# A change to a kernel

A Trainium2 kernel in raw Bass. Each change is traced through the code before it is run; then its result is given, and at the end why.

## The inputs

From the reference program:

~~~python
D_MODEL = 2048
BATCH = 1
SEQ = 512
DEPTH = 1
D_MIX = D_MODEL
SGU_WIDTH = D_MIX // 4
SGU_HEADS = 4
SGU_HEAD_DIM = SGU_WIDTH // SGU_HEADS
SGU_CHUNK = 128
CONV_CH = D_MIX // 4
CONV_K = 31
ATTN_WIDTH = D_MIX // 2
ATTN_HEADS = 8
ATTN_HEAD_DIM = ATTN_WIDTH // ATTN_HEADS
DILATED_CONFIGS = ((128, 1), (512, 4), (2048, 16))
QBLK = 128
D_IN = 2 * SGU_WIDTH + 2 * CONV_CH + 3 * ATTN_WIDTH
IN_SPLITS = (SGU_WIDTH, 2 * SGU_WIDTH, 2 * SGU_WIDTH + CONV_CH, 2 * SGU_WIDTH + 2 * CONV_CH,
             2 * SGU_WIDTH + 2 * CONV_CH + ATTN_WIDTH, 2 * SGU_WIDTH + 2 * CONV_CH + 2 * ATTN_WIDTH)
N_GROUPS = 4
EXPERTS_PER_GROUP = 8
N_EXPERTS = N_GROUPS * EXPERTS_PER_GROUP
TOP_K = 2
D_EXPERT = D_MODEL // 4
MOE_BLK = 128
EPS = 1e-6
kernel_name = "hymba_gmlp_conformer_dilated_attn_hmoe"
_drawn_inputs = setup_inputs
def setup_inputs(seed: int = 0) -> dict:
    key = jax.random.key(seed)
    ks = jax.random.split(key, 24)
    f32 = jnp.float32
    def nrm(k, shape, scale):
        return jax.random.normal(k, shape, f32) * scale
    return {
        "x": nrm(ks[0], (BATCH, SEQ, D_MODEL), 1.0),
        "norm1": 1.0 + nrm(ks[1], (DEPTH, D_MODEL), 0.02),
        "w_in": nrm(ks[2], (DEPTH, D_MODEL, D_IN), D_MODEL ** -0.5),
        "sgu_norm": 1.0 + nrm(ks[3], (DEPTH, SGU_WIDTH), 0.02),
        "sgu_w": nrm(ks[4], (DEPTH, SGU_HEADS, SGU_CHUNK, SGU_CHUNK), SGU_CHUNK ** -0.5),
        "sgu_b": 1.0 + nrm(ks[5], (DEPTH, SGU_HEADS, SGU_CHUNK), 0.02),
        "conv_w": nrm(ks[6], (DEPTH, CONV_K, CONV_CH), CONV_K ** -0.5),
        "conv_b": nrm(ks[7], (DEPTH, CONV_CH), 0.02),
        "conv_ln_g": 1.0 + nrm(ks[8], (DEPTH, CONV_CH), 0.02),
        "conv_ln_b": nrm(ks[9], (DEPTH, CONV_CH), 0.02),
        "q_norm": 1.0 + nrm(ks[10], (DEPTH, ATTN_HEAD_DIM), 0.02),
        "k_norm": 1.0 + nrm(ks[11], (DEPTH, ATTN_HEAD_DIM), 0.02),
        "out_norm": 1.0 + nrm(ks[12], (DEPTH, D_MIX), 0.02),
        "w_out": nrm(ks[13], (DEPTH, D_MIX, D_MODEL), D_MIX ** -0.5),
        "norm2": 1.0 + nrm(ks[14], (DEPTH, D_MODEL), 0.02),
        "w_router_group": nrm(ks[15], (DEPTH, D_MODEL, N_GROUPS), D_MODEL ** -0.5),
        "b_router_group": nrm(ks[16], (DEPTH, N_GROUPS), 0.01),
        "w_router_expert": nrm(ks[17], (DEPTH, D_MODEL, N_EXPERTS), D_MODEL ** -0.5),
        "b_router_expert": nrm(ks[18], (DEPTH, N_EXPERTS), 0.01),
        "w_expert_gate": nrm(ks[19], (DEPTH, N_EXPERTS, D_MODEL, D_EXPERT), D_MODEL ** -0.5),
        "w_expert_up": nrm(ks[20], (DEPTH, N_EXPERTS, D_MODEL, D_EXPERT), D_MODEL ** -0.5),
        "w_expert_down": nrm(ks[21], (DEPTH, N_EXPERTS, D_EXPERT, D_MODEL), D_EXPERT ** -0.5),
    }
def setup_inputs(seed=0):
    import zlib
    import numpy as np
    out = dict(_drawn_inputs(seed))
    spreads = {}
    factors = {'sgu_norm': 8.0,
     'sgu_b': 7.81,
     'conv_ln_g': 4.082,
     'conv_ln_b': 4.059,
     'q_norm': 2.871,
     'k_norm': 3.54,
     'norm2': 2.877,
     'b_router_group': 8.0,
     'b_router_expert': 6.132}
    for name, (base, spread) in spreads.items():
        noise = np.random.default_rng([zlib.crc32(name.encode()), seed]).standard_normal(out[name].shape)
        drawn = base * np.exp(spread * noise) if base else spread * noise
        out[name] = __import__('jax').numpy.asarray(drawn.astype(out[name].dtype))
    for name, factor in factors.items():
        out[name] = (out[name] * factor).astype(out[name].dtype)
    return out
~~~

## The kernel

This version passes the check below. Parts that the changes do not touch are left out, as marked.

~~~python
import math
from contextlib import ExitStack
import numpy as np
import concourse.bass as bass
from concourse import mybir
F32 = mybir.dt.float32
I32 = mybir.dt.int32
F32R = mybir.dt.float32r
ALU = mybir.AluOpType
ACT = mybir.ActivationFunctionType
AX = mybir.AxisListType.X
P = 128
T = 512
D = 2048
TT = T // P
KT = D // P
W = 512
CH = 2048
HC = CH // 2
QS = 32
H = 8
TAPS = 31
E = 32
EG = 8
NG = E // EG
FE = 512
FT = FE // P
TB = 64
NBLK = E + 2 * T // TB
NT = NBLK + 1
RC = 64
EC = 12
EPS = 1e-6
SCALE = P ** -0.5
OFF = -1.0e30
GONE = -3.0e38
NOWHERE = 1 << 20
BIG = 64.0
C_ID, C_ONE, C_LOW, C_TRI, C_BAND = 0, 128, 256, 384, 512
C_GI = C_BAND + W
C_EI = C_GI + TT * NG
C_EG = C_EI + TT * E
C_P = C_EG + TT * E
C_HALF = C_P + 1
C_TH = C_HALF + 1
C_SLOT = C_TH + T // TB - 1
C_BLK = C_SLOT + P
C_PAIR = C_BLK + NT
C_FOLD = C_PAIR + 2 * TT
NC_CONST = C_FOLD + 36
K_CW, K_LG, K_LB, K_OB = 0, 128, 132, 136
K_Q, K_K, K_SB = 140, 141, 142
K_N2, K_N2R = 146, 162
NC_COLS = 178
R_SGU, R_OA = 0, 512
Q_V, Q_B, Q_A, Q_QK, Q_O, QUADS = 0, 2, 4, 6, 10, 14
class Chain:
    def __init__(self, eng, sem, base=0):
        self.eng, self.sem, self.base, self.n = eng, sem, base, 0
    def add(self, ins):
        ins.then_inc(self.sem, 1)
        self.n += 1
    def wait(self):
        self.eng.wait_ge(self.sem, self.base + self.n)
    def link(self, ins):
        self.add(ins)
        self.wait()
def build(nc, x, consts, cols, rows_a, row_c, row_n1, rbias, sgu_wt, w_stream, w_rt,
          w_gate, w_up, w_down, out):
    with ExitStack() as ctx:
        def sb(name, shape, dt=F32):
            return ctx.enter_context(nc.sbuf_tensor(name, shape, dt))
        def sem(name):
            return ctx.enter_context(nc.semaphore(name))
        y_dram = nc.dram_tensor("y_rows", [4 * T, D // 2], F32, kind="Internal").ap()
        def shared(*shapes):
            with ExitStack() as place:
                return [place.enter_context(nc.sbuf_tensor(name, shape, dt)) for name, shape, dt in shapes]
# ... lines 79 to 85 left out
        mixT = sb("mixT", [P, KT, T])
        cst = sb("cst", [P, NC_CONST])
        col = sb("col", [P, NC_COLS])
        rowa = sb("rowa", [P, 2 * W])
        sguw = sb("sguw", [P, 4, P])
        ss = sb("ss", [P, 16])
        rs = sb("rs", [P, 16])
        nmax = sb("nmax", [P, TT])
        pmax = sb("pmax", [P, TT])
        den = sb("den", [P, 2 * TT])
        rden = sb("rden", [P, TT])
        cwj = sb("cwj", [P, 32])
        eps = sb("eps", [P, 1])
        dest_i = sb("dest_i", [P, 2, TT], I32)
        gates = sb("gates", [P, 2, TT])
        sched = sb("sched", [1, P + 1], I32)
        tab_row = sb("tab_row", [P, NT], I32)
        tab_rs = sb("tab_rs", [P, NT])
        slot_i = sb("slot_i", [P, 2, TT], I32)
        blk_i = sb("blk_i", [P, 2, TT], I32)
        ss_h = sb("ss_h", [P, TT, 4])
        idx_row = sb("idx_row", [2 * TB, 1], I32)
        ident = cst[:, C_ID:C_ID + P]
        ones = cst[:, C_ONE:C_ONE + P]
        low = cst[:, C_LOW:C_LOW + P]
        def rows_by_tile(ap):
            return ap.rearrange("(t p) n -> p t n", p=P)
        def slot(c):
            return arena[:, c * CH:(c + 1) * CH]
        w_hi = [w_parts[:, i * HC:(i + 1) * HC] for i in range(2)]
        w_lo = [w_parts[:, CH + i * HC:CH + (i + 1) * HC] for i in range(2)]
        x_rows = mixT[:, :, :].rearrange("p k t -> p (k t)").rearrange("p (t n) -> p t n", t=TT)
        def hn_parts(k):
            return hn_high[:, k, :], hn_low[:, k, :]
        def mix_parts(k):
            home = mix_ab if k < 8 else mix_c
            return home[:, k % 8, :], home[:, 8 + k % 8, :]
        mix_c = hn_high
        def low_part(eng, low, x, high):
            return eng.tensor_tensor(low, x, high.bitcast(F32), ALU.subtract)
        vt = arena[:, 4 * CH:6 * CH].rearrange("p (t n) -> p t n", t=TT)
        tmp = arena[:, 6 * CH:12 * CH]
        n1row = tmp[:, 0:2048]
        hn = [tmp[:, 2048:4096], tmp[:, 4096:6144]]
        x_sq = tmp[:, 6144:8192]
        u_sb = tmp[:, 0:2048].rearrange("p (t n) -> p t n", t=TT)
        va = tmp[:, 2048:4096].rearrange("p (t n) -> p t n", t=TT)
        BB = 6144
        sig = tmp[:, BB:BB + 512]
        ZW = W + 32
        z = [tmp[:, BB + 512 + ZW * i:BB + 512 + ZW * (i + 1)] for i in range(2)]
        sqb = tmp[:, BB:BB + 2048].rearrange("p (j n) -> p j n", j=4)
        cbuf = tmp[:, BB + 2112:BB + 4160].rearrange("p (j n) -> p j n", j=4)
        mu = tmp[:, BB + 4160:BB + 4672]
        rb = tmp[:, BB + 4672:BB + 5184]
        yc = tmp[:, 0:4096].rearrange("p (t n) -> p t n", t=TT)
        qT = [tmp[:, 4096 + 1024 * i:4608 + 1024 * i] for i in range(2)]
        kT = [tmp[:, 4608 + 1024 * i:5120 + 1024 * i] for i in range(2)]
        sqq, sqk = tmp[:, 6144:6656], tmp[:, 6656:7168]
        rqk = [tmp[:, 7168:7680], tmp[:, 10752:11264]]
        sp_ = [tmp[:, 7680 + 512 * i:8192 + 512 * i] for i in range(2)]
        pT = [tmp[:, 8704 + 512 * i:9216 + 512 * i] for i in range(2)]
        rowc = tmp[:, 9728:10752]
        wrt = tmp[:, 4 * CH:4 * CH + KT * RC].rearrange("p (k n) -> p k n", n=RC)
        rbr = tmp[:, 4 * CH + 1024:4 * CH + 1024 + TT * 36].rearrange("p (t n) -> p t n", t=TT)
        h_sq = tmp[:, 4 * CH + 1200:4 * CH + 1712]
        hT_all = arena[:, 4 * CH:8 * CH].rearrange("p (k n) -> p k n", k=KT)
        junk_a = mixT[:, 8:12, :]
        junk_c = hnT[:, 0:8, :].rearrange("p (t k) n -> p t (k n)", t=TT)
        rt = hnT[:, :, :].rearrange("p k t -> p (k t)")
        logitT = rt[:, 6144:6144 + T]
        place = rt[:, R_DEST:R_DEST + 2 * TT].rearrange("p (k t) -> p k t", k=2)
        oh_slot = rt[:, 2048:2048 + 2 * TT * P].rearrange("p (i n) -> p i n", n=P)
        oh_blk, oh_pair, oh_rs = (rt[:, 3072 + 512 * i:3072 + 512 * i + 2 * TT * NT]
                                  .rearrange("p (i n) -> p i n", n=NT) for i in range(3))
        blk = mixT[:, :, :].rearrange("p k t -> p (k t)")
        xg = blk[:, 0:D // 2]
        at_slot = blk[:, D // 2:D // 2 + 2 * TT * TB].rearrange("p (i n) -> p i n", n=TB)
        picks = blk[:, D // 2 + 512:D // 2 + 512 + TT * TB].rearrange("p (t n) -> p t n", t=TT)
        ysb = blk[:, D:D + 2 * W]
        gu = blk[:, D + 2 * W:D + 3 * W]
        xgT = blk[:, 2 * D:2 * D + KT * TB]
        sg, hT = (blk[:, 5120 + i * FT * TB:5120 + (i + 1) * FT * TB] for i in range(2))
        yrow = [[slot(2 * t + k) for k in range(2)] for t in range(TT)]
        bank = [ctx.enter_context(nc.psum_tensor(f"bank{i}", [P, W], F32)) for i in range(8)]
        acc, pat = bank[0:4], bank[4:8]
        z_bank = pat[0:3] + acc[2:3]
        u_bank = acc[0:2] + pat[1:3]
        cacc = pat[0][:, :]
        guT = bank[1][:, :].rearrange("p (f n) -> p f n", f=FT)
        eps_set = sem("eps_set")
        x_in = [sem(f"x_in{t}") for t in range(TT)]
        const_in = sem("const_in")
        ident_in = sem("ident_in")
        n1_in = sem("n1_in")
        rowc_in = sem("rowc_in")
        n2_in = sem("n2_in")
        w_in_slot = [sem(f"w_in_slot{c}") for c in range(2)]
        w_hi_ready = sem("w_hi_ready")
        w_lo_ready = sem("w_lo_ready")
        lo_evac = sem("lo_evac")
        dve_own = sem("dve_own")
        hn_ready = sem("hn_ready")
        turned = sem("turned")
        act_evac = sem("act_evac")
        proj_steps = sem("proj_steps")
        z_ready = sem("z_ready")
        sig_ready = sem("sig_ready")
        conv_own = sem("conv_own")
        conv_done = sem("conv_done")
        b_sum = sem("b_sum")
        b_cent = sem("b_cent")
        b_norm = sem("b_norm")
        b_sq = sem("b_sq")
        b_silu = sem("b_silu")
        b_mixed = sem("b_mixed")
        sguw_ready = sem("sguw_ready")
        va_normed = sem("va_normed")
        spatial = sem("spatial")
        ya_ready = sem("ya_ready")
        qk_sq = sem("qk_sq")
        qk_sum = sem("qk_sum")
        qkT_ready = sem("qkT_ready")
        qk_root = sem("qk_root")
        r_own = sem("r_own")
        stat_ready = sem("stat_ready")
        root_done = sem("root_done")
        s_ready = sem("s_ready")
        s_max = sem("s_max")
        s_masked = sem("s_masked")
        p_ready = sem("p_ready")
        p_turned = sem("p_turned")
        pT_ready = sem("pT_ready")
        pv_done = sem("pv_done")
        rden_ready = sem("rden_ready")
        o_done = sem("o_done")
        yc_ready = sem("yc_ready")
        h_added = sem("h_added")
        h_sq_done = sem("h_sq_done")
# ... lines 225 to 232 left out
        sched_col = sem("sched_col")
        sched_row = sem("sched_row")
        sched_ready = sem("sched_ready")
        onehots = sem("onehots")
        tabs_made = sem("tabs_made")
        tabs_ready = sem("tabs_ready")
        e_in_slot = [sem(f"e_in_slot{c}") for c in range(EC)]
        e_used = sem("e_used")
# ... lines 241 to 243 left out
        xg_made = sem("xg_made")
        xg_evac = sem("xg_evac")
        idx_r_ready = sem("idx_r_ready")
        xg_turned = sem("xg_turned")
# ... lines 248 to 259 left out
        CR_Z, CR_QK, CR_S, CR_PT, CR_O = 2, 2, 4, 4, 1
        CR_E, CR_GU, CR_GT, CR_SG, CR_H, CR_Y, CR_YS = EC, 1, 1, 1, 1, 1, 16
        EV_V = 16
        EV_U = EV_V + 8
        EV_A = EV_U + 8
        EV_C = EV_A + 4
        EV_R = EV_C + 8
        EV_END = EV_R + 16
        counts = {}
        def wait_alone(eng, *waits):
            for i in range(len(waits)):
                if (eng, i) not in counts:
                    counts[eng, i] = eng.alloc_register(f"count{i}")
                eng.reg_mov(counts[eng, i], waits[i][1])
            eng.wait_ge(const_in, 16 * 3)
            for i, (s, _) in enumerate(waits):
                eng.wait_ge(s, counts[eng, i])
        block = ctx.enter_context(nc.Block())
        @block.sync
        def _(sp):
            sp.dma_start(x_rows[:, 0, :], x[0:P, :]).then_inc(x_in[0], 16)
            sp.dma_start(n1row, row_n1).then_inc(n1_in, 16)
            sp.dma_start(cst[:, :], consts).then_inc(ident_in, 16)
            for t in range(1, TT):
                sp.dma_start(x_rows[:, t, :], x[t * P:(t + 1) * P, :]).then_inc(x_in[t], 16)
# ... lines 285 to 289 left out
            def stream(q, c):
                src = w_stream[4 * q + c] if isinstance(q, int) else \
                    w_stream[bass.ds(q * 4 + c, 1)].rearrange("o p n -> (o p) n")
                wait_alone(sp, (w_lo_ready, q * 16 + (4 * c - 4)))
                sp.dma_start(slot(c % 2), src).then_inc(w_in_slot[c % 2], 16)
# ... lines 295 to 307 left out
            def expert(c, e):
                if c < 8:
                    m = w_gate if c % 2 == 0 else w_up
                    k = (c // 2) * 4
                    return m[e].rearrange("o (p k) n -> (o p) k n", k=KT)[:, k:k + 4, :]
                return w_down[e].rearrange("o (f p) n -> f (o p) n", p=P)[c - 8]
            def dst(c):
                return slot(c).rearrange("p (k n) -> p k n", k=4) if c < 8 else slot(c)
            def first_expert(*chunks):
                for c in chunks:
                    sp.dma_start(dst(c), expert(c, slice(0, 1))).then_inc(e_in_slot[c], 16)
# ... lines 319 to 327 left out
            first_expert(10)
            sp.wait_ge(sched_ready, 1)
            nb = sp.value_load(sched[0:1, P:P + 1], min_val=E, max_val=NBLK)
            with sp.Fori(1, nb) as b:
                e = sp.value_load(sched[0:1, bass.ds(b, 1)], min_val=0, max_val=E - 1)
                before = sp.value_load(sched[0:1, bass.ds(b - 1, 1)], min_val=0, max_val=E - 1)
                for c in range(EC):
                    wait_alone(sp, (e_used, b * EC + (c + 1)))
# ... lines 336 to 348 left out
        def _(pool):
# ... lines 350 to 358 left out
            pool.dma_start(idx_row[0:1, :].bitcast(F32), x[0:1, 0:1]).then_inc(y_stored, CR_YS)
            pool.wait_ge(sched_ready, 1)
            nb = pool.value_load(sched[0:1, P:P + 1], min_val=E, max_val=NBLK)
            with pool.Fori(0, nb) as b:
                wait_alone(pool, (idx_r_ready, b + 1), (y_evac_a, b + (CR_Y + 1)),
# ... lines 364 to 368 left out
        def _(pe):
            def turn(dst_bank, col0, src, idn, rows, last=None):
                m = pe.transpose(dst_bank[0:rows, col0:col0 + src.shape[0]], src, idn)
                if last is not None:
                    m.then_inc(last, 1)
            pe.wait_ge(ident_in, 16)
            for t in range(TT):
                pe.wait_ge(hn_ready, t + 1)
                for q in range(4):
# ... lines 378 to 380 left out
                    for i in range(4):
                        k = q * 4 + i
                        turn(bank[f % 8], i * P, hn[t % 2][:, k * P:(k + 1) * P], ident, P,
                             turned if i == 3 else None)
            pe.wait_ge(lo_evac, 16)
            def three(bank_, a, b, first, last):
                pe.matmul(bank_, a[0], b[0], start=first, stop=False)
                pe.matmul(bank_, a[1], b[0], start=False, stop=False)
                return pe.matmul(bank_, a[0], b[1], start=False, stop=last)
            def half_split(q, h):
                pe.wait_ge(w_lo_ready, q * 16 + (2 * h + 2))
            def tokens_step(h, j, parts, banks=acc):
                for i in range(2):
                    k = 2 * h + i
                    m = three(banks[j][:, :], [a[:, j * P:(j + 1) * P] for a in parts(k)],
                              [w[h % 2][:, i * W:(i + 1) * W] for w in (w_hi, w_lo)], k == 0, k == KT - 1)
                m.then_inc(proj_steps, 1)
            def half_tokens(h, q, parts, free, banks=acc):
                half_split(q, h)
                for j in range(TT):
                    if h == 0:
                        free(j)
                    tokens_step(h, j, parts, banks)
            def tile_step(c, k, q):
                h = 2 * c + k // 8
                if k % 8 == 0:
                    half_split(q, h)
                m = three(acc[c][:, :], [w[h % 2][:, (k % 8) * P:(k % 8 + 1) * P] for w in (w_hi, w_lo)],
                          hn_parts(k), k == 0, k == KT - 1)
                if k % 2 == 1:
                    m.then_inc(proj_steps, 1)
# ... lines 412 to 425 left out
            def free_va(j):
                if j < 2:
                    pe.wait_ge(act_evac, EV_U + 1 + j)
                else:
                    pe.wait_ge(z_ready, CR_Z + 4)
# ... lines 431 to 441 left out
            def proj_head(h, q, c0, lo, hi):
                for s in range(lo, hi):
                    w, k = divmod(s, KT)
                    if k == 0:
                        if w == 0:
                            pe.wait_ge(qkT_ready, h * 2 + (CR_QK - 2))
                    tile_step(c0 + w, k, q)
# ... lines 449 to 464 left out
            for n in range(TT):
# ... lines 466 to 468 left out
                for i in range(4):
                    turn(pat[n], i * P, u_sb[:, n, i * P:(i + 1) * P], ident, P, turned if i == 3 else None)
            pe.wait_ge(lo_evac, 20)
            def norm_sums(g):
                pe.wait_ge(s_masked, g * 4 + CR_S)
                for w, sq in enumerate((sqq, sqk)):
                    pe.wait_ge(qk_sq, g * 2 + (w + 1))
                    pe.matmul(pat[w][:, :], ones, sq, start=True, stop=True).then_inc(qk_sum, 1)
            def scores(g, par, qi):
                if qi == 0:
                    pe.wait_ge(qkT_ready, g * 2 + (CR_QK + 2))
                if qi >= 2:
                    pe.wait_ge(s_masked, g * 4 + (CR_S + qi - 1))
                n = (qi + 1) * P
                pe.matmul(pat[qi % 2][:, 0:n], qT[par][:, qi * P:n], kT[par][:, 0:n],
                          start=True, stop=True).then_inc(s_ready, 1)
            def turn_p(g, qi):
                pe.wait_ge(p_ready, g * 4 + (qi + 1))
                pe.wait_ge(pT_ready, g * 4 + (CR_PT + qi))
                for j in range(qi + 1):
                    turn(pat[2], j * P, sp_[qi % 2][:, j * P:(j + 1) * P], ident, P,
                         p_turned if j == qi else None)
            def pv(g, qi):
                pe.wait_ge(pT_ready, g * 4 + (CR_PT + qi + 1))
                if qi == 0:
                    pe.wait_ge(o_done, g + CR_O)
                for j in range(qi + 1):
                    v_head = vt[:, j, bass.ds(g * P, P)] if not isinstance(g, int) else vt[:, j, g * P:(g + 1) * P]
                    m = pe.matmul(pat[3][:, qi * P:(qi + 1) * P], pT[qi % 2][:, j * P:(j + 1) * P], v_head,
                                  start=(j == 0), stop=(j == qi))
                m.then_inc(pv_done, 1)
            def attention_part(g, par, s):
                if s == 0:
                    norm_sums(g)
                if 1 <= s <= 4:
                    scores(g, par, s - 1)
                if 2 <= s <= 5:
                    turn_p(g, s - 2)
                if 3 <= s <= 6:
                    pv(g, s - 3)
            CUTS = [0, 2, 14, 18, 22, 25, 28, 32]
# ... lines 510 to 519 left out
            ATT = ((0,), (), (1,), (2,), (3,), (4,), (5,), (6,))
# ... lines 521 to 533 left out
            for n in range(TT):
                pe.wait_ge(yc_ready, n + 1)
                for w in range(2):
                    f = 2 * n + w
                    if f >= 4:
                        pe.wait_ge(lo_evac, 20 + f - 3)
                    if f < 4:
                        pe.wait_ge(o_done, CR_O + H)
                    for i in range(4):
                        turn(pat[f % 4], i * P, yc[:, n, (4 * w + i) * P:(4 * w + i + 1) * P], ident, P,
                             turned if i == 3 else None)
            pe.wait_ge(lo_evac, 28)
            for h in range(4, 8):
                half_tokens(h, Q_O, mix_parts, None)
            def group_added(g):
                return lambda j: pe.wait_ge(h_added, g * 4 + (j - 3))
            with pe.Fori(1, 3) as g:
                for h in range(8):
                    half_tokens(h, g + Q_O, mix_parts, group_added(g))
            def turn_h(g, banks):
                for t in range(TT):
                    pe.wait_ge(h_added, 4 * g + t + 1)
                    pe.wait_ge(act_evac, EV_R + (4 * (g - 1) + t + 1 if g else 0))
                    for i in range(4):
                        k = 4 * g + i
                        turn(banks[t], i * P, xh[:, t, k * P:(k + 1) * P], ident, P, turned if i == 3 else None)
            for h in range(8):
                half_tokens(h, QUADS - 1, mix_parts, group_added(3))
                if h in (1, 3, 5):
                    turn_h(h // 2, pat)
            def router(k_lo, k_hi):
                for k in range(k_lo, k_hi):
                    m = pe.matmul(pat[3][(k % 2) * RC:(k % 2 + 1) * RC, :], wrt[:, k, :], hT_all[:, k, :],
                                  start=(k < 2), stop=(k >= KT - 2))
                return m
            pe.wait_ge(act_evac, EV_R + 12)
            pe.wait_ge(wrt_scaled, 1)
            router(0, 12)
            turn_h(3, pat[0:3] + acc[0:1])
            pe.wait_ge(act_evac, EV_R + 16)
            router(12, KT).then_inc(logits, 1)
            pe.wait_ge(logitT_ready, 1)
            for t in range(TT):
                m = pe.matmul(bank[1][:, t * 36:(t + 1) * 36], logitT[:, t * P:(t + 1) * P],
                              cst[:, C_FOLD:C_FOLD + 36], start=True, stop=True)
            m.then_inc(folded, 1)
            pgu, pguT, px, py, pxg = bank[0], bank[1], bank[2:4], bank[4:6], bank[6:8]
            def x_block(k):
                at = (k % 8 * 2 + k // 8) * TB
                return xgT[:, at:at + TB]
            def pick_rows(n):
                for t in range(TT):
                    for w in range(2):
                        k = 4 * n + 8 * w
                        m = pe.matmul(pxg[n][w * TB:(w + 1) * TB, :].rearrange("s (k p) -> s k p", p=P), picks[:, t, :],
                                      xh[:, t, :].rearrange("t (p k) -> t k p", k=KT)[:, k:k + 4, :],
                                      start=(t == 0), stop=(t == TT - 1))
                m.then_inc(xg_made, 1)
            def turn_rows(n):
                for i in range(4):
                    turn(px[n], i * P, xg[:, (4 * n + i) * P:(4 * n + i + 1) * P], ident, P,
                         xg_turned if i == 3 else None)
            pe.wait_ge(picked, 1)
            taken = rt[:, 0:TT * E]
            pe.matmul(bank[2][:, 0:TT * E], low, taken, start=True, stop=True)
            pe.matmul(bank[2][:, TT * E:2 * TT * E], ones, taken, start=True, stop=True).then_inc(ranked, 1)
            pe.wait_ge(sched_col, 1)
            pe.transpose(bank[3][0:1, 0:P], ss[:, 15:16], ident).then_inc(sched_row, 1)
            pe.wait_ge(picks_ready, 1)
            for n in range(2):
                pick_rows(n)
            for n, vals in enumerate((oh_pair, oh_rs)):
                pe.wait_ge(onehots, n + 1)
                for i in range(2 * TT):
                    m = pe.matmul(bank[4 + n][:, 0:NT], oh_slot[:, i, :], vals[:, i, :],
                                  start=(i == 0), stop=(i == 2 * TT - 1))
                m.then_inc(tabs_made, 1)
            pe.sem_inc(e_used, CR_E)
            pe.wait_ge(sched_ready, 1)
            nb = pe.value_load(sched[0:1, P:P + 1], min_val=E, max_val=NBLK)
            for n in range(2):
                pe.wait_ge(xg_evac, n + 1)
                turn_rows(n)
            with pe.Fori(0, nb) as b:
                pe.wait_ge(xgT_ready, b * 2 + 2)
                for c in range(4):
                    pe.wait_ge(e_in_slot[2 * c], b * 16 + 16)
                    pe.wait_ge(e_in_slot[2 * c + 1], b * 16 + 16)
                    if c == 0:
                        pe.wait_ge(gu_ready, b + CR_GU)
                    for i in range(4):
                        k = 4 * c + i
                        for w in range(2):
                            m = pe.matmul(pgu[w * TB:(w + 1) * TB, :], x_block(k),
                                          slot(2 * c + w)[:, i * FE:(i + 1) * FE], start=(k == 0), stop=(k == KT - 1))
                            if i == 3:
                                m.then_inc(e_used, 1)
                pe.wait_ge(gu_ready, b + (CR_GU + 1))
                for f in range(FT):
                    turn(pguT, f * P, gu[:, f * P:(f + 1) * P], ident, P, gu_turned if f == FT - 1 else None)
                pe.wait_ge(picks_ready, b + 2)
                pick_rows(0)
                pe.wait_ge(hT_ready, b + (CR_H + 1))
                pe.wait_ge(y_evac_a, b + CR_Y)
                pe.wait_ge(y_evac_v, b + CR_Y)
                for f in range(FT):
                    pe.wait_ge(e_in_slot[8 + f], b * 16 + 16)
                    for n, w in ((0, 0), (0, 1), (1, 0), (1, 1)):
                        m = pe.matmul(py[n][w * TB:(w + 1) * TB, :], hT[:, f * TB:(f + 1) * TB],
                                      slot(8 + f)[:, (2 * w + n) * W:(2 * w + n + 1) * W], start=(f == 0), stop=(f == FT - 1))
                    m.then_inc(e_used, 1)
                pick_rows(1)
                for n in range(2):
                    pe.wait_ge(xg_evac, b * 2 + (n + 3))
                    turn_rows(n)
        @block.scalar
        def _(act):
            def evac(dst, src):
                nc.scalar.activation(dst, src, ACT.Copy).then_inc(act_evac, 1)
            def root(dst, src, width):
                nc.scalar.activation(dst, src, ACT.Sqrt, bias=eps[:, 0:1], scale=1.0 / width).then_inc(root_done, 1)
            act.wait_ge(eps_set, 1)
            def high(dst, src):
                nc.scalar.activation(dst, src, ACT.Copy).then_inc(act_evac, 1)
            def split(q, h):
                q, h = q + h // 8, h % 8
                c = h // 2
                act.wait_ge(w_in_slot[c % 2], q * 32 + (16 * (c // 2) + 16))
                if not (isinstance(q, int) and 8 * q + h < 2):
                    late = 2 if isinstance(q, int) and q == Q_O and h in (2, 4) else 0
                    act.wait_ge(proj_steps, q * QS + (4 * h - 4 + late))
                nc.scalar.activation(w_hi[h % 2], slot(c % 2)[:, (h % 2) * HC:(h % 2 + 1) * HC],
                                     ACT.Copy).then_inc(w_hi_ready, 1)
            def x_stats(t):
                act.wait_ge(x_in[t], 16)
                nc.scalar.activation(x_sq, x_rows[:, t, :], ACT.Square, accum_out=ss[:, t:t + 1]).then_inc(stat_ready, 1)
                act.wait_ge(stat_ready, t + 1)
                root(rs[:, t:t + 1], ss[:, t:t + 1], D)
            x_stats(0)
            x_stats(1)
            for f in range(16):
                t, q = divmod(f, 4)
                act.wait_ge(turned, f + 1)
                high(hn_high[:, 4 * q:4 * q + 4, t * P:(t + 1) * P],
                     bank[f % 8][:, :].rearrange("p (k n) -> p k n", k=4))
                if q == 3 and t + 2 < TT:
                    x_stats(t + 2)
# ... lines 681 to 711 left out
            act.wait_ge(stat_ready, 8)
            root(rs[:, 4:8], ss[:, 4:8], W)
            split(Q_QK, 2)
            for j in range(4):
# ... lines 716 to 724 left out
            act.wait_ge(stat_ready, 12)
            root(rs[:, 8:12], ss[:, 8:12], W)
            split(Q_QK, 4)
            for n in range(TT):
                act.wait_ge(turned, 16 + n + 1)
                high(mix_ab[:, 0:4, n * P:(n + 1) * P], pat[n][:, :].rearrange("p (k n) -> p k n", k=4))
            def squares(h, q, c0):
                for w, sq in enumerate((sqq, sqk)):
                    act.wait_ge(proj_steps, q * QS + (8 * (c0 + w) + 8))
                    if not isinstance(h, int) or h > 0:
                        act.wait_ge(qk_sum, h * 2 + (w - 1))
                    nc.scalar.activation(sq, acc[c0 + w][:, :], ACT.Square).then_inc(qk_sq, 1)
            def qk_roots(g):
                for w in range(2):
                    act.wait_ge(qk_sum, g * 2 + (w + 1))
                    nc.scalar.activation(rqk[w], pat[w][:, :], ACT.Sqrt, bias=eps[:, 0:1], scale=1.0 / P)\
                        .then_inc(qk_root, 1)
# ... lines 742 to 773 left out
            act.wait_ge(stat_ready, 21)
            root(rs[:, 12:16], ss[:, 12:16], 2 * W)
            for n in range(TT):
                for w in range(2):
# ... lines 778 to 788 left out
            def h_turned(g, banks):
                for t in range(TT):
                    act.wait_ge(turned, 28 + 4 * g + t + 1)
                    evac(hT_all[:, 4 * g:4 * g + 4, t * P:(t + 1) * P],
                         banks[t][:, :].rearrange("p (k n) -> p k n", k=4))
# ... lines 794 to 798 left out
            act.wait_ge(stat_ready, 22)
            root(rs[:, 0:TT], ss[:, 0:TT], D)
            for n, (lo, hi) in enumerate(((R_EXG, R_EXG + TT * NG), (R_EX2, R_EX2 + TT))):
                act.wait_ge(exp_in, n + 1)
                nc.scalar.activation(rt[:, lo:hi], rt[:, lo:hi], ACT.Exp).then_inc(gate_exp, 1)
            py = bank[4:6]
            def xg_out(base, n):
                act.wait_ge(xg_turned, base)
                act.wait_ge(xg_made, base + (n + 1))
                nc.scalar.activation(xg[:, n * W:(n + 1) * W], bank[6 + n][:, :], ACT.Copy).then_inc(xg_evac, 1)
            act.wait_ge(xg_made, 1)
            nc.scalar.activation(xg[:, 0:W], bank[6][:, :], ACT.Copy).then_inc(xg_evac, 1)
            act.wait_ge(xg_made, 2)
            nc.scalar.activation(xg[:, W:2 * W], bank[7][:, :], ACT.Copy).then_inc(xg_evac, 1)
            act.sem_inc(sg_ready, CR_SG)
            act.sem_inc(y_evac_a, CR_Y)
            act.wait_ge(sched_ready, 1)
            nb = act.value_load(sched[0:1, P:P + 1], min_val=E, max_val=NBLK)
            with act.Fori(0, nb) as b:
                act.wait_ge(gu_turned, b + (CR_GT + 1))
# ... lines 819 to 827 left out
        def _(dve):
            own = Chain(dve, dve_own)
            roots = [0]
            def inverse(ap, root_number=None):
                roots[0] += 1
                dve.wait_ge(root_done, root_number or roots[0])
                own.link(nc.vector.reciprocal(ap, ap))
            def sum_sq(scratch, src, c):
                nc.vector.tensor_tensor_reduce(out=scratch, in0=src, in1=src, scale=1.0, scalar=0.0,
                                               op0=ALU.mult, op1=ALU.add, accum_out=ss[:, c:c + 1])\
                    .then_inc(stat_ready, 1)
            def low_turned(f, low, src, high):
                dve.wait_ge(act_evac, f)
                low_part(nc.vector, low, src[:, :].rearrange("p (k n) -> p k n", k=4), high).then_inc(lo_evac, 1)
            def low_x(t):
                for q in range(4):
                    at = (slice(None), slice(4 * q, 4 * q + 4), slice(t * P, (t + 1) * P))
                    low_turned(4 * t + q + 1, hn_low[at], bank[(4 * t + q) % 8], hn_high[at])
            dve.wait_ge(n1_in, 16)
            for t in range(TT):
# ... lines 848 to 856 left out
            for hh in range(4):
                m = nc.vector.tensor_tensor(sguw[:, hh, :], sguw[:, hh, :], cst[:, C_TRI:C_TRI + P], ALU.mult)
                if hh < 3:
                    own.add(m)
# ... lines 861 to 865 left out
            STEPS = TAPS
# ... lines 867 to 931 left out
            def qk_norm(g, c0):
                for w, dst in enumerate((qT[c0 // 2], kT[c0 // 2])):
                    dve.wait_ge(qk_root, g * 2 + (w + 1))
                    nc.vector.reciprocal(rqk[w], rqk[w]).then_inc(r_own, 1)
                    dve.wait_ge(r_own, g * 2 + (w + 1))
                    nc.vector.scalar_tensor_tensor(out=dst, in0=acc[c0 + w][:, :], scalar=col[:, K_Q + w:K_Q + w + 1],
                                                   in1=rqk[w], op0=ALU.mult, op1=ALU.mult).then_inc(qkT_ready, 1)
            def mask_max(g):
                for qi in range(TT):
# ... lines 941 to 944 left out
                    nc.vector.tensor_tensor_reduce(
                        out=sp_[qi % 2][:, 0:n], in0=pat[qi % 2][:, 0:n], in1=cst[:, C_BAND + T - n:C_BAND + T],
                        scale=1.0, scalar=-3.0e38, op0=ALU.add, op1=ALU.max, accum_out=pmax[:, qi:qi + 1])\
                        .then_inc(s_max, 1)
# ... lines 949 to 951 left out
            def rows_out(g):
                dve.wait_ge(p_ready, g * 4 + 4)
                nc.vector.reciprocal(rden[:, :], den[:, 0:TT]).then_inc(rden_ready, 1)
                dve.wait_ge(rden_ready, g + 1)
                dve.wait_ge(pv_done, g * 4 + 4)
                for qi in range(TT):
                    dst = yc[:, qi, g * P:(g + 1) * P] if isinstance(g, int) else yc[:, qi, bass.ds(g * P, P)]
                    m = nc.vector.tensor_scalar(dst, pat[3][:, qi * P:(qi + 1) * P], rden[:, qi:qi + 1], None, ALU.mult)
                m.then_inc(o_done, 1)
# ... lines 961 to 979 left out
            dve.wait_ge(stat_ready, 20)
            nc.vector.tensor_tensor(ss[:, 12:16], ss[:, 12:16], ss[:, 0:4], ALU.add).then_inc(stat_ready, 1)
            inverse(rs[:, 12:12 + TT])
            dve.wait_ge(rowc_in, 16)
# ... lines 984 to 1007 left out
            dve.wait_ge(h_sq_done, 4 * TT + 1)
            nc.vector.tensor_reduce(ss[:, 0:TT], ss_h[:, :, :], AX, ALU.add).then_inc(stat_ready, 1)
            def r3(o, n):
                return rt[:, o:o + TT * n].rearrange("p (t n) -> p t n", t=TT)
            def per_tile(ap, n):
                return ap.unsqueeze(2).to_broadcast([P, TT, n])
            taken, oh1, oh2 = r3(R_TAKEN, E), r3(R_OH1, E), r3(R_OH2, E)
            lg, le, eq, pos = r3(R_LG, 36), r3(R_LE, E), r3(R_EQ, E), r3(R_POS, E)
            exg, eqg = r3(R_EXG, NG), r3(R_EQG, NG)
            one = lambda i: rt[:, R_ONE + TT * i:R_ONE + TT * (i + 1)]
            gmax, gsum, gi, m1, i1, m2, i2, gg, g2r, den2, d1 = (one(i) for i in range(11))
            ex2 = rt[:, R_EX2:R_EX2 + TT]
            c3 = lambda o, n: cst[:, o:o + TT * n].rearrange("p (t n) -> p t n", t=TT)
            v = nc.vector
            dve.wait_ge(logits, 1)
# ... lines 1023 to 1025 left out
            for t in range(TT):
                own.add(v.scalar_tensor_tensor(out=lg[:, t, :], in0=bank[1][:, t * 36:(t + 1) * 36],
                                               scalar=rs[:, t:t + 1], in1=rbr[:, t, :], op0=ALU.mult, op1=ALU.add))
            own.wait()
# ... lines 1030 to 1036 left out
            def largest(mx, ix, oh):
                own.link(v.tensor_reduce(mx, le, AX, ALU.max))
                own.link(v.tensor_tensor(eq, le, per_tile(mx, E), ALU.not_equal))
                own.link(v.scalar_tensor_tensor(out=pos, in0=eq, scalar=BIG, in1=c3(C_EI, E), op0=ALU.mult, op1=ALU.add))
                own.link(v.tensor_reduce(ix, pos, AX, ALU.min))
                own.link(v.tensor_tensor(oh, c3(C_EI, E), per_tile(ix, E), ALU.is_equal))
# ... lines 1043 to 1050 left out
            own.link(v.tensor_tensor(den2, den2, gsum, ALU.mult))
            own.link(v.reciprocal(gates[:, 0, :], den2))
            own.link(v.tensor_tensor(gates[:, 1, :], gates[:, 0, :], ex2, ALU.mult))
            dve.wait_ge(ranked, 1)
            cnt, nblk, over = rt[:, R_CNT:R_CNT + E], rt[:, R_NB:R_NB + E], rt[:, R_OVER:R_OVER + E * (T // TB - 1)]
            sums = r3(R_SUMS, E)
            own.link(v.tensor_copy(sums, bank[2][:, TT * E:2 * TT * E].rearrange("p (t e) -> p t e", t=TT)))
            for t in range(1, TT):
                own.link(v.tensor_tensor(sums[:, t, :], sums[:, t, :], sums[:, t - 1, :], ALU.add))
            over = over.rearrange("p (e m) -> p e m", e=E)
            M = T // TB - 1
            own.link(v.tensor_tensor(over, sums[:, TT - 1, :].unsqueeze(2).to_broadcast([P, E, M]),
                                     cst[:, C_TH:C_TH + M].unsqueeze(1).to_broadcast([P, E, M]), ALU.is_gt))
            own.link(v.tensor_reduce(nblk, over, AX, ALU.add))
            own.link(v.tensor_scalar(nblk, nblk, 1.0, None, ALU.add))
            a, bb = rt[:, R_SA:R_SA + E], rt[:, R_SB:R_SB + E]
            own.link(v.tensor_copy(a, nblk))
            s = 1
            while s < E:
                own.add(v.tensor_copy(bb[:, 0:s], a[:, 0:s]))
                own.link(v.tensor_tensor(bb[:, s:E], a[:, s:E], a[:, 0:E - s], ALU.add))
                a, bb = bb, a
                s *= 2
            own.link(v.tensor_copy(sched[0:1, P:P + 1], a[0:1, E - 1:E]))
            own.link(v.tensor_tensor(bb, a, nblk, ALU.subtract))
            own.link(v.tensor_scalar(cnt, bb, cst[:, C_P:C_P + 1], None, ALU.is_le))
            own.link(v.tensor_reduce(ss[:, 14:15], cnt, AX, ALU.add))
            v.tensor_scalar(ss[:, 15:16], ss[:, 14:15], -1.0, None, ALU.add).then_inc(sched_col, 1)
            own.link(v.tensor_scalar(bb, bb, float(TB), None, ALU.mult))
            own.link(v.tensor_tensor(pos, bank[2][:, 0:TT * E].rearrange("p (t e) -> p t e", t=TT),
                                     bb.unsqueeze(1).to_broadcast([P, TT, E]), ALU.add))
            own.link(v.tensor_tensor(pos[:, 1:TT, :], pos[:, 1:TT, :], sums[:, 0:TT - 1, :], ALU.add))
            def pick_slots(n=0):
                v.tensor_tensor(at_slot, cst[:, C_SLOT:C_SLOT + TB].unsqueeze(1).to_broadcast([P, 2 * TT, TB]),
                                place.rearrange("p k t -> p (k t)").unsqueeze(2).to_broadcast([P, 2 * TT, TB]),
                                ALU.is_equal).then_inc(at_slot_ready, 1)
                dve.wait_ge(at_slot_ready, n + 1)
                v.tensor_tensor(picks, at_slot[:, 0:TT, :], at_slot[:, TT:2 * TT, :], ALU.add).then_inc(picks_ready, 1)
            for k, (oh, at) in enumerate(((oh1, eq), (oh2, le))):
                own.add(v.tensor_tensor(at, pos, oh, ALU.mult))
            own.wait()
            for k, at in enumerate((eq, le)):
                own.add(v.tensor_reduce(place[:, k, :], at, AX, ALU.add))
            own.wait()
            pick_slots()
            own.link(v.tensor_copy(dest_i[:, :, :], place))
            own.add(v.tensor_scalar(slot_i[:, :, :], dest_i[:, :, :], TB - 1, None, ALU.bitwise_and))
            own.link(v.tensor_scalar(blk_i[:, :, :], dest_i[:, :, :], TB.bit_length() - 1, None,
                                     ALU.logical_shift_right))
            def pairs_by(ap, n):
                return ap.rearrange("p k t -> p (k t)").unsqueeze(2).to_broadcast([P, 2 * TT, n])
            own.add(v.tensor_tensor(oh_blk, cst[:, C_BLK:C_BLK + NT].unsqueeze(1).to_broadcast([P, 2 * TT, NT]),
                                    pairs_by(blk_i[:, :, :], NT), ALU.is_equal))
            own.link(v.tensor_tensor(oh_slot, cst[:, C_SLOT:C_SLOT + P].unsqueeze(1).to_broadcast([P, 2 * TT, P]),
                                     pairs_by(slot_i[:, :, :], P), ALU.is_equal))
            v.tensor_tensor(oh_pair, oh_blk, cst[:, C_PAIR:C_PAIR + 2 * TT].unsqueeze(2)
                            .to_broadcast([P, 2 * TT, NT]), ALU.mult).then_inc(onehots, 1)
            for k in range(2):
                m = v.tensor_tensor(oh_rs[:, k * TT:(k + 1) * TT, :], oh_blk[:, k * TT:(k + 1) * TT, :],
                                    rs[:, 0:TT].unsqueeze(2).to_broadcast([P, TT, NT]), ALU.mult)
                if k == 0:
                    own.add(m)
            m.then_inc(onehots, 1)
            dve.wait_ge(sched_row, 1)
            v.tensor_copy(sched[0:1, 0:P], bank[3][0:1, 0:P]).then_inc(sched_ready, 1)
            dve.wait_ge(tabs_made, 1)
            v.tensor_scalar(tab_row[:, :], bank[4][:, 0:NT], 2.0, cst[:, C_HALF:C_HALF + 1],
                            ALU.mult, ALU.add).then_inc(tabs_ready, 1)
            dve.wait_ge(tabs_made, 2)
            v.tensor_copy(tab_rs[:, :], bank[5][:, 0:NT]).then_inc(tabs_ready, 1)
            dve.sem_inc(gu_ready, CR_GU)
            dve.sem_inc(gu_turned, CR_GT)
            dve.sem_inc(hT_ready, CR_H)
            dve.sem_inc(y_evac_v, CR_Y)
            dve.wait_ge(sched_ready, 1)
            nb = dve.value_load(sched[0:1, P:P + 1], min_val=E, max_val=NBLK)
            def rows_turned(base):
                for w in range(2):
                    dve.wait_ge(xg_turned, base + (w + 1))
                    v.tensor_tensor(xgT[:, w * W:(w + 1) * W].rearrange("p (k n) -> p k n", n=TB),
                                    bank[2 + w][:, :].rearrange("p (k n) -> p k n", n=TB),
                                    col[:, K_N2R + 8 * w:K_N2R + 8 * w + 8].unsqueeze(2).to_broadcast([P, 8, TB]),
                                    ALU.mult).then_inc(xgT_ready, 1)
            rows_turned(0)
            dve.wait_ge(tabs_ready, 2)
            with dve.Fori(0, nb) as b:
                dve.wait_ge(e_used, b * EC + (CR_E + 8))
                dve.wait_ge(gu_turned, b + CR_GT)
                v.tensor_scalar(gu, bank[0][:, :], tab_rs[:, bass.ds(b, 1)], None, ALU.mult)\
                    .then_inc(gu_ready, 1)
                v.tensor_scalar(place, place, float(TB), None, ALU.subtract).then_inc(place_ready, 1)
                dve.wait_ge(place_ready, b + 1)
                dve.wait_ge(xg_made, b * 2 + 2)
                pick_slots(b + 1)
                dve.wait_ge(sg_ready, b + (CR_SG + 1))
                dve.wait_ge(e_used, b * EC + CR_E)
                v.tensor_tensor(hT.rearrange("p (f n) -> p f n", f=FT), guT[:, :, TB:P],
                                sg.rearrange("p (f n) -> p f n", f=FT), ALU.mult).then_inc(hT_ready, 1)
                dve.wait_ge(y_stored, b * 16 + CR_YS)
                v.tensor_copy(idx_row[:, :], tab_row[:, bass.ds(b, 1)]).then_inc(idx_r_ready, 1)
                dve.wait_ge(e_used, b * EC + (CR_E + EC))
                v.tensor_copy(ysb[:, W:2 * W], bank[5][:, :]).then_inc(y_evac_v, 1)
                rows_turned(b * 2 + 2)
            for t in range(TT):
                h = xh[:, t, :]
                dve.wait_ge(yrow_in[t], 32)
                v.scalar_tensor_tensor(out=h, in0=yrow[t][0], scalar=gates[:, 0, t:t + 1], in1=h,
                                       op0=ALU.mult, op1=ALU.add).then_inc(part_sum, 1)
                dve.wait_ge(part_sum, t + 1)
                v.scalar_tensor_tensor(out=h, in0=yrow[t][1], scalar=gates[:, 1, t:t + 1], in1=h,
                                       op0=ALU.mult, op1=ALU.add).then_inc(out_ready, 1)
R_TAKEN, R_OH1, R_OH2, R_LE, R_EQ, R_POS = (TT * E * i for i in range(6))
R_LG = TT * E * 6
R_EXG = R_LG + TT * 36
R_EQG = R_EXG + TT * NG
R_EX2 = R_EQG + TT * NG
R_ONE = R_EX2 + TT
R_CNT = R_ONE + TT * 11
R_NB = R_CNT + NT
R_SA = R_NB + E
R_SB = R_SA + E
R_OVER = R_SB + E
R_SUMS = R_OVER + E * (T // TB - 1)
R_DEST = R_SUMS + TT * E
def shape_constants():
    c = np.zeros((P, NC_CONST), np.float32)
    p = np.arange(P)
    c[:, C_ID:C_ID + P] = np.eye(P)
    c[:, C_ONE:C_ONE + P] = 1.0
    c[:, C_LOW:C_LOW + P] = p[:, None] < p[None, :]
    c[:, C_TRI:C_TRI + P] = p[:, None] <= p[None, :]
    d = p[:, None] + (T - P) - np.arange(T)[None, :]
    n = np.zeros(d.shape)
    for window, dil in ((128, 1), (512, 4), (2048, 16)):
        n += (d >= 0) & (d <= window) & (d % dil == 0)
    c[:, C_BAND:C_BAND + T] = np.where(n > 0, np.log(np.maximum(n, 1)) / SCALE, OFF)
    c[:, C_GI:C_GI + TT * NG] = np.tile(np.arange(NG) + BIG, TT)
    c[:, C_EI:C_EI + TT * E] = np.tile(np.arange(E), TT)
    c[:, C_EG:C_EG + TT * E] = np.tile(np.arange(E) // EG, TT)
    c[:, C_P] = p
    c[:, C_HALF] = 2 * NOWHERE + (p >= TB)
    c[:, C_TH:C_TH + T // TB - 1] = TB * np.arange(1, T // TB)
    c[:, C_SLOT:C_SLOT + P] = np.arange(P) % TB
    c[:, C_BLK:C_BLK + NT] = np.arange(NT)
    c[:, C_PAIR:C_PAIR + 2 * TT] = np.arange(2 * TT)[None, :] * P + p[:, None] - NOWHERE
    c[:, C_FOLD:C_FOLD + 36] = (p[:, None] % RC) == np.arange(36)[None, :]
    return c
def kernel(**inputs):
    import concourse.bacc as bacc
# ... lines 1200 to 1202 left out
    def by_tile(v):
        return v.reshape(-1, P).T
    def spread(v):
        return np.broadcast_to(v, (P, v.shape[-1]))
# ... lines 1207 to 1212 left out
    U, VA, CA, CG, QQ, KK, VV = 0, 512, 1024, 1536, 2048, 3072, 4096
    def token_group(w, c0):
        return w[:, c0:c0 + W].reshape(4, 4, P, W).transpose(0, 2, 1, 3).reshape(4, P, CH)
    def tiles(*starts):
        return np.stack([w_in[:, c:c + P].reshape(KT, P, P).transpose(1, 0, 2).reshape(P, CH) for c in starts])
# ... lines 1218 to 1236 left out
    args = [nc.dram_tensor(k, list(v.shape), mybir.dt.from_np(v.dtype), kind="ExternalInput").ap()
            for k, v in ins.items()]
    out = nc.dram_tensor("out_rows", [T, D], F32, kind="ExternalOutput").ap()
# ... lines 1240 to 1243 left out
~~~

## The check

Each version is built for the chip and then run in the instruction-level simulator with its race detector on. The run must end, and the outputs must be finite and agree with the reference within bounds. A version can fail by a data race, a semaphore race, a deadlock, NaN or inf, wrong values, a read of memory that it has not written, or a refusal by the build. The simulator fills memory that was never written with NaN and refuses most reads of bytes that still belong to an earlier tile.

## Change 1, to the kernel above

~~~diff
--- before.py
+++ after.py
@@ -156,8 +156,9 @@
         logitT = rt[:, 6144:6144 + T]
         place = rt[:, R_DEST:R_DEST + 2 * TT].rearrange("p (k t) -> p k t", k=2)
         oh_slot = rt[:, 2048:2048 + 2 * TT * P].rearrange("p (i n) -> p i n", n=P)
-        oh_blk, oh_pair, oh_rs = (rt[:, 3072 + 512 * i:3072 + 512 * i + 2 * TT * NT]
-                                  .rearrange("p (i n) -> p i n", n=NT) for i in range(3))
+        oh_blk = rt[:, 3072:3072 + 2 * TT * NT].rearrange("p (i n) -> p i n", n=NT)
+        oh_vals = rt[:, 3584:3584 + 4 * TT * NT].rearrange("p (i n) -> p i n", n=2 * NT)
+        oh_pair, oh_rs = oh_vals[:, :, 0:NT], oh_vals[:, :, NT:2 * NT]
         blk = mixT[:, :, :].rearrange("p k t -> p (k t)")
         xg = blk[:, 0:D // 2]
         at_slot = blk[:, D // 2:D // 2 + 2 * TT * TB].rearrange("p (i n) -> p i n", n=TB)
@@ -598,22 +599,21 @@
             pe.matmul(bank[2][:, 0:TT * E], low, taken, start=True, stop=True)
             pe.matmul(bank[2][:, TT * E:2 * TT * E], ones, taken, start=True, stop=True).then_inc(ranked, 1)
             pe.wait_ge(sched_col, 1)
-            pe.transpose(bank[3][0:1, 0:P], ss[:, 15:16], ident).then_inc(sched_row, 1)
+            pe.transpose(bank[0][0:1, 0:P], ss[:, 15:16], ident).then_inc(sched_row, 1)
             pe.wait_ge(picks_ready, 1)
             for n in range(2):
                 pick_rows(n)
-            for n, vals in enumerate((oh_pair, oh_rs)):
-                pe.wait_ge(onehots, n + 1)
-                for i in range(2 * TT):
-                    m = pe.matmul(bank[4 + n][:, 0:NT], oh_slot[:, i, :], vals[:, i, :],
-                                  start=(i == 0), stop=(i == 2 * TT - 1))
-                m.then_inc(tabs_made, 1)
+            for n in range(2):
+                pe.wait_ge(xg_evac, n + 1)
+                turn_rows(n)
+            pe.wait_ge(onehots, 2)
+            for i in range(2 * TT):
+                m = pe.matmul(bank[4][:, 0:2 * NT], oh_slot[:, i, :], oh_vals[:, i, :],
+                              start=(i == 0), stop=(i == 2 * TT - 1))
+            m.then_inc(tabs_made, 1)
             pe.sem_inc(e_used, CR_E)
             pe.wait_ge(sched_ready, 1)
             nb = pe.value_load(sched[0:1, P:P + 1], min_val=E, max_val=NBLK)
-            for n in range(2):
-                pe.wait_ge(xg_evac, n + 1)
-                turn_rows(n)
             with pe.Fori(0, nb) as b:
                 pe.wait_ge(xgT_ready, b * 2 + 2)
                 for c in range(4):
@@ -1112,12 +1112,7 @@
                     own.add(m)
             m.then_inc(onehots, 1)
             dve.wait_ge(sched_row, 1)
-            v.tensor_copy(sched[0:1, 0:P], bank[3][0:1, 0:P]).then_inc(sched_ready, 1)
-            dve.wait_ge(tabs_made, 1)
-            v.tensor_scalar(tab_row[:, :], bank[4][:, 0:NT], 2.0, cst[:, C_HALF:C_HALF + 1],
-                            ALU.mult, ALU.add).then_inc(tabs_ready, 1)
-            dve.wait_ge(tabs_made, 2)
-            v.tensor_copy(tab_rs[:, :], bank[5][:, 0:NT]).then_inc(tabs_ready, 1)
+            v.tensor_copy(sched[0:1, 0:P], bank[0][0:1, 0:P]).then_inc(sched_ready, 1)
             dve.sem_inc(gu_ready, CR_GU)
             dve.sem_inc(gu_turned, CR_GT)
             dve.sem_inc(hT_ready, CR_H)
@@ -1132,6 +1127,10 @@
                                     col[:, K_N2R + 8 * w:K_N2R + 8 * w + 8].unsqueeze(2).to_broadcast([P, 8, TB]),
                                     ALU.mult).then_inc(xgT_ready, 1)
             rows_turned(0)
+            dve.wait_ge(tabs_made, 1)
+            v.tensor_scalar(tab_row[:, :], bank[4][:, 0:NT], 2.0, cst[:, C_HALF:C_HALF + 1],
+                            ALU.mult, ALU.add).then_inc(tabs_ready, 1)
+            v.tensor_copy(tab_rs[:, :], bank[4][:, NT:2 * NT]).then_inc(tabs_ready, 1)
             dve.wait_ge(tabs_ready, 2)
             with dve.Fori(0, nb) as b:
                 dve.wait_ge(e_used, b * EC + (CR_E + 8))
~~~

### Trace

**Step 1. The diff by hunk.**
- Views: `oh_blk` stays at `rt` 3072. `oh_pair` and `oh_rs` become interleaved halves of `oh_vals` at 3584, with rows of 2*NT.
- PE: the schedule transpose targets bank 0 instead of bank 3. `turn_rows(0/1)` (banks 2, 3, `xg_evac`, `xg_turned`) moves ahead of the table matmuls. Those merge into one group of eight in `bank[4][:, 0:2 * NT]` behind `onehots` 2, with one `tabs_made` increment.
- DVE: the `sched` copy reads bank 0. The two table reads leave the place before the four `sem_inc` calls.
- DVE: they return after `rows_turned(0)`, both reading bank 4 behind `tabs_made` 1.

**Step 2. Sizes.** NBLK = 32 + 1024/64 = 48, so NT = 49. `oh_blk` covers 3072..3463 and `oh_slot` covers 2048..3071. `oh_vals` has 4*4*49 = 784 elements = 8 rows of 98, covering 3584..4367. The old views covered 3584..3975 and 4096..4487, so only 3976..4095 is newly written. `R_DEST` works out from R_LG 768, R_EXG 912, R_EQG 928, R_EX2 944, R_ONE 948, R_CNT 992, R_NB 1041, R_SA 1073, R_SB 1105, R_OVER 1137, R_SUMS 1361 to 1489, so `place` ends at 1496. `logitT` starts at 6144. No live routing buffer is overlapped. The strip 3976..4095 also lies in `junk_c = hnT[:, 0:8, :]`, like 3584..3975, which was already rewritten at this point. The lines using `junk_c` are left out, but its name and span give the strip no different treatment.

**Step 3. Are all 98 columns written before PE reads them?** The `oh_pair` write fills columns 0..48 of all eight rows and increments `onehots`. The `oh_rs` writes fill columns 49..97 of rows 0..3 (k = 0), then rows 4..7 (k = 1), and the latter brings `onehots` to 2. The k = 0 write has only `own.add`, but it precedes k = 1 on DVE, whose queue the Trainium skill's PSUM page calls strict FIFO. The same coverage of the k = 0 write existed at the old second wait. `pe.wait_ge(onehots, 2)` therefore covers `oh_vals`, and `oh_slot` was linked earlier.

**Step 4. Matmul operands.** For i = 0, the stationary operand is [128, 128] and the moving operand is [128, 98] with unit step; the output is 98 fp32 = 392 bytes of bank 4. `start` is set only at i = 0 and `stop` only at i = 7. Both halves open and close together, so no second group clears bits in the middle. Each column sums the same eight products as before. `bank[4][:, 0:NT]` is the pair table and `[:, NT:2 * NT]` the `rs` table, matching the view order.

**Step 5. Bank 0 before the transpose.** The last earlier writer is `turn_h(3, pat[0:3] + acc[0:1])`, with t = 3 in bank 0, behind `h_added` 16. PE then waits `act_evac` EV_R + 16 before `router(12, KT)`, which covers the evacuation of that fourth tile. The fold uses bank 1. No reader of bank 0 remains when the transpose starts.

**Step 6. Bank 0 after the transpose.** DVE waits `sched_row` 1 and copies row 0 into `sched`, incrementing `sched_ready` on completion. The next PE write to bank 0 is `pgu` at b = 0. Before it stand `pe.wait_ge(sched_ready, 1)` and `xgT_ready` 2. Between them PE writes banks 6, 7, 2, 3 and 4 only. No collision with the copy is possible.

**Step 7. Could the moved `turn_rows` overwrite bank 2 or 3 while DVE reads?** Bank 2 holds the rank sums. DVE reads it in the `sums` copy and in `own.link(v.tensor_tensor(pos, bank[2]...` . The second comes after the `sched_col` increment, so that semaphore is insufficient. PE has also passed `picks_ready` 1, whose instruction follows that linked read through `own.wait()`. Bank 2 is free. Bank 3 was formerly held by the schedule row; that row now sits in bank 0, so `turn_rows(1)` no longer needs `sched_ready`. The remaining earlier bank 3 use, `acc[3]`, is covered by `h_added` 16.

**Step 8. Inputs of the moved transposes.** ACT makes `xg` halves after `xg_made` 1 and 2, ahead of its own `sched_ready` wait. PE waits `xg_evac` 1 and 2 before the respective turns. The source bytes are complete, and banks 6 and 7 are evacuated before any later `pick_rows`.

**Step 9. Can the new order deadlock?**
- PE increments `sched_row`, then needs `picks_ready` 1, `xg_evac` 1 and 2, and `onehots` 2.
- DVE produces the picks and both `onehots` before it waits for `sched_row`.
- DVE then copies `sched`, waits `sched_ready` 1, runs `rows_turned(0)` on `xg_turned` 1 and 2, and only then waits `tabs_made` 1.
- PE issues both turns before the table matmuls and needs nothing further from DVE than `onehots`.

The chain has no cycle. The printed `tabs_made` waiter asks for 1, the new total. `tabs_ready` still receives two increments, both from DVE, before its wait for 2.

**Step 10. Do the early credits release bank 4 too soon?** `dve.sem_inc(y_evac_v, CR_Y)` now precedes the table reads, and ACT's `y_evac_a` credit is early too. At b = 0 PE could pass both waits with bank 4 unread. Before them, however, stands `pe.wait_ge(hT_ready, b + (CR_H + 1))`, which is 2. The early credit gives only 1; the second comes from the `hT` multiply in the DVE loop. That loop begins after `dve.wait_ge(tabs_ready, 2)`, met only when both reads have completed. PE can run `pgu` into bank 0 meanwhile, which is another bank. `turn(pguT...)` needs `gu_ready` 2, also from inside the loop. Bank 4 stays intact.

**Step 11. Other credits and trips.** `gu_ready` 1 permits the b = 0 write of bank 0, already covered in step 6. The PE `sem_inc(e_used, 12)` still precedes all twelve per-trip increments; SP's b = 1, c = 0 wait is 13, as before. On trip b = 20 PE needs `xgT_ready` 42: two from before the loop plus forty from trips 0..19. On the last trip, b = 47 at most, it needs 96 = 2 + 94. Table column 47 exists in 49. These counts are untouched.

**Step 12. Table readers.** `tab_rs[:, bass.ds(b, 1)]` and `tab_row[:, bass.ds(b, 1)]` are read by DVE inside the loop, behind `tabs_ready` 2. Pool is gated by `idx_r_ready`. Each DVE read of bank 4 has one PSUM input and an SBUF output. Meanwhile `rows_turned(0)` writes `xgT` at `blk` 4096..5119, clear of `at_slot` 1024..1535, `picks` 1536..1791 and `xg` 0..1023.

**Step 13. Weighing.** The riskiest new access is the late DVE read of bank 4 against the b = 0 `py[0]` write, because the credits are now issued first; `hT_ready` 2 behind `tabs_ready` 2 orders it. The second is the early overwrite of bank 2, ordered by `picks_ready` 1. No fault was found in values, counts or legality. The forecast is that the version passes.

Verdict before the run: it passes the check (chance of passing: 92 in 100).

### Result

The version passed the check.

## Why change 1 passed

A near version failed with a data race:

~~~text
PsumBankConflict: PSUM bank conflict (core 0): PE WRITE(bank3) and the earlier DVE READ(bank3) both use PSUM bank 3, partitions 0-31, and nothing orders them: the earlier instruction is DVE instruction #551 and engine PE is only synchronized with DVE instructions through #542.
Prior Instruction I-5039 : DVE TensorCopy wait:S[sched_row]>=1 out=[dt.int32@sched_set:[[129, 1], [1, 128]]] in=[dt.float32@bank3_set:[[512, 1], [1, 128]]]  update:S[sched_ready]++1
[cut]
~~~

From that version to this one:

~~~diff
--- before.py
+++ after.py
@@ -600,5 +600,5 @@
             pe.matmul(bank[2][:, TT * E:2 * TT * E], ones, taken, start=True, stop=True).then_inc(ranked, 1)
             pe.wait_ge(sched_col, 1)
-            pe.transpose(bank[3][0:1, 0:P], ss[:, 15:16], ident).then_inc(sched_row, 1)
+            pe.transpose(bank[0][0:1, 0:P], ss[:, 15:16], ident).then_inc(sched_row, 1)
             pe.wait_ge(picks_ready, 1)
             for n in range(2):
@@ -1113,5 +1113,5 @@
             m.then_inc(onehots, 1)
             dve.wait_ge(sched_row, 1)
-            v.tensor_copy(sched[0:1, 0:P], bank[3][0:1, 0:P]).then_inc(sched_ready, 1)
+            v.tensor_copy(sched[0:1, 0:P], bank[0][0:1, 0:P]).then_inc(sched_ready, 1)
             dve.sem_inc(gu_ready, CR_GU)
             dve.sem_inc(gu_turned, CR_GT)
~~~

The change moves `turn_rows(n)`, which writes banks 2 and 3, ahead of `pe.wait_ge(sched_ready, 1)`. That wait was what kept the second transpose group off bank 3 until DVE had copied the schedule row.

The near version kept the row in bank 3. Its message names DVE's `TensorCopy` from bank 3, which waits `sched_row` and increments `sched_ready`, against a PE write of bank 3, with PE synchronized only through DVE #542 while the copy is #551. The message does not print the PE instruction; it is likely the first transpose of `turn_rows(1)`. The waits added since the schedule transpose are `picks_ready` 1 and `xg_evac` 1 and 2, and none follows the copy; the `onehots` wait stands only after the turns.

Here both lines use `bank[0][0:1, 0:P]`. The next PE write to bank 0 is `pgu` in the loop, and `pe.wait_ge(sched_ready, 1)` still stands before it. In the passing kernel bank 3 was safe because that same wait stood before `turn_rows`.

The deciding rule is the PSUM page's: two engines on one bank and quadrant must be ordered by semaphore, reads included. The message applies the same rule to partitions 0-31.

The trace in hindsight. The forecast was right. Steps 6 and 7 decided it: the row sits in bank 0 behind `sched_ready`, and `turn_rows(1)` no longer needs that wait on bank 3.

Step 2 holds in "only 3976..4095 is newly written": the eight rows of 98 end at 4367 and the old views covered 3584..3975 and 4096..4487, so that strip is the only new part. 

Step 2 leans on left-out `junk_c` users for that strip. The run reported no conflict there, at bank 4 with its early credits, or in the waits of step 9; the chip itself was not run.

To carry over. When PE work is moved ahead of a semaphore wait, list every PSUM bank it writes and check that each bank's last reader on another engine is covered by a wait that still stands before the write.
